# A change to a kernel

A Trainium2 kernel in Tile for eight cores. Each change is traced through the code before it is run; then its result is given, and at the end why.

## The inputs

From the reference program:

~~~python
D_MODEL = 1024
BATCH = 1
SEQ = 256
DEPTH = 2
N_A_LAYERS = DEPTH // 2
N_B_LAYERS = DEPTH - N_A_LAYERS
A_CHUNK = 128
A_GROUPS = 8
A_WIDTH = 2 * D_MODEL
A_GROUP_DIM = A_WIDTH // A_GROUPS
B_HEADS = 16
B_HEAD_DIM = D_MODEL // B_HEADS
B_BLOCK = 256
B_TOPK = 3
B_QCHUNK = 32
N_EXPERTS = 64
TOP_K = 8
N_GROUPS = 8
TOPK_GROUPS = 4
EXPERT_DIM = 256
SHARED_DIM = 256
ROUTED_SCALE = 2.5
MOE_ROW_BLOCK = 128
RMS_EPS = 1e-6
LN_EPS = 1e-5
NEG_INF = -1e30
kernel_name = 'hybrid_gmlp_moba_moe_yoco'
_drawn_inputs = setup_float32
def setup_float32(seed: int = 0) -> dict:
    key = jax.random.key(0)
    ks = jax.random.split(key, 32)
    f32 = jnp.float32
    def nrm(k, shape, s):
        return jax.random.normal(k, shape, f32) * s
    D = D_MODEL
    return {
        'x': nrm(ks[0], (BATCH, SEQ, D), 1.0),
        'c': nrm(ks[1], (BATCH, D), 1.0),
        'ada_w': nrm(ks[2], (DEPTH, D, 6 * D), 0.2 * D ** -0.5),
        'ada_b': nrm(ks[3], (DEPTH, 6 * D), 0.02),
        'norm_mix': 1.0 + nrm(ks[4], (DEPTH, D), 0.02),
        'norm_ffn': 1.0 + nrm(ks[5], (DEPTH, D), 0.02),
        'a_w_in': nrm(ks[6], (N_A_LAYERS, D, 2 * A_WIDTH), D ** -0.5),
        'a_b_in': nrm(ks[7], (N_A_LAYERS, 2 * A_WIDTH), 0.02),
        'a_ln_g': 1.0 + nrm(ks[8], (N_A_LAYERS, A_WIDTH), 0.02),
        'a_ln_b': nrm(ks[9], (N_A_LAYERS, A_WIDTH), 0.02),
        'a_w_s': nrm(ks[10], (N_A_LAYERS, A_GROUPS, A_CHUNK, A_CHUNK), 0.5 * A_CHUNK ** -0.5),
        'a_b_s': 1.0 + nrm(ks[11], (N_A_LAYERS, A_GROUPS, A_CHUNK), 0.02),
        'a_w_out': nrm(ks[12], (N_A_LAYERS, A_WIDTH, D), A_WIDTH ** -0.5),
        'kv_norm': 1.0 + nrm(ks[13], (D,), 0.02),
        'kv_ada_w': nrm(ks[14], (D, 2 * D), 0.2 * D ** -0.5),
        'kv_ada_b': nrm(ks[15], (2 * D,), 0.02),
        'kv_w_k': nrm(ks[16], (D, D), D ** -0.5),
        'kv_w_v': nrm(ks[17], (D, D), D ** -0.5),
        'b_w_q': nrm(ks[18], (N_B_LAYERS, D, D), D ** -0.5),
        'b_w_o': nrm(ks[19], (N_B_LAYERS, D, D), D ** -0.5),
        'moe_router': nrm(ks[20], (DEPTH, D, N_EXPERTS), D ** -0.5),
        'moe_bias': nrm(ks[21], (DEPTH, N_EXPERTS), 0.01),
        'moe_w_gate': nrm(ks[22], (DEPTH, N_EXPERTS, D, EXPERT_DIM), D ** -0.5),
        'moe_w_up': nrm(ks[23], (DEPTH, N_EXPERTS, D, EXPERT_DIM), D ** -0.5),
        'moe_w_down': nrm(ks[24], (DEPTH, N_EXPERTS, EXPERT_DIM, D), EXPERT_DIM ** -0.5),
        'sh_w_gate': nrm(ks[25], (DEPTH, D, SHARED_DIM), D ** -0.5),
        'sh_w_up': nrm(ks[26], (DEPTH, D, SHARED_DIM), D ** -0.5),
        'sh_w_down': nrm(ks[27], (DEPTH, SHARED_DIM, D), SHARED_DIM ** -0.5),
        'final_norm': 1.0 + nrm(ks[28], (D,), 0.02),
    }
def setup_float32(seed=0):
    import zlib
    import numpy as np
    out = dict(_drawn_inputs(seed))
    spreads = {}
    factors = {'norm_mix': 8.0,
     'norm_ffn': 3.374,
     'a_b_in': 8.0,
     'a_ln_g': 8.0,
     'a_ln_b': 8.0,
     'a_b_s': 8.0,
     'kv_norm': 8.0,
     'kv_ada_w': 3.145,
     'kv_ada_b': 8.0,
     'final_norm': 2.739}
    for name, (base, spread) in spreads.items():
        noise = np.random.default_rng([zlib.crc32(name.encode()), seed]).standard_normal(out[name].shape)
        drawn = base * np.exp(spread * noise) if base else spread * noise
        out[name] = __import__('jax').numpy.asarray(drawn.astype(out[name].dtype))
    for name, factor in factors.items():
        out[name] = (out[name] * factor).astype(out[name].dtype)
    return out
def setup_inputs():
    return {k: jnp.asarray(v).astype(jnp.bfloat16) for k, v in setup_float32(0).items()}
~~~

## The kernel

This version passes the check below.

~~~python
from contextlib import ExitStack
from concourse import mybir, bass
BF = mybir.dt.bfloat16
F16 = mybir.dt.float16
F32 = mybir.dt.float32
AF = mybir.ActivationFunctionType
ALU = mybir.AluOpType
AX = mybir.AxisListType
W = ("core_a", "core_b", "hbm")
G = [list(range(8))]
NEXP = 9
def input_shard_spec():
    return {
        "c": (None, W),
        "ada_w": (None, W, None),
        "kv_ada_w": (W, None),
        "a_ln_g": (None, W),
        "a_ln_b": (None, W),
        "a_w_s": (None, W, None, None),
        "a_b_s": (None, W, None),
        "a_w_out": (None, W, None),
        "kv_w_k": (None, W),
        "kv_w_v": (None, W),
        "b_w_q": (None, None, W),
        "b_w_o": (None, W, None),
        "moe_w_gate": (None, W, None, None),
        "moe_w_up": (None, W, None, None),
        "moe_w_down": (None, W, None, None),
        "sh_w_gate": (None, None, W),
        "sh_w_up": (None, None, W),
        "sh_w_down": (None, W, None),
    }
def kernel(tc, ins, outs):
    nc = tc.nc
    es = ExitStack()
    with es:
        cst = es.enter_context(tc.tile_pool(name="cst", bufs=1))
        exp = es.enter_context(tc.tile_pool(name="exp", bufs=NEXP))
        wk = es.enter_context(tc.tile_pool(name="wk", bufs=2))
        ps = es.enter_context(tc.tile_pool(name="ps", bufs=4, space=bass.MemoryType.PSUM))
        pacc = es.enter_context(tc.tile_pool(name="pacc", bufs=1, space=bass.MemoryType.PSUM))
        def T(shape, dt, name):
            return cst.tile(shape, dt, name=name)
        def bank(name):
            return ps.tile([128, 512], F32, name=name, tag="bk")
        def bankh(name, dt=F16):
            return ps.tile([128, 1024], dt, name=name, tag="bk")
        def accs(name):
            return [pacc.tile([128, 512], F32, name=f"{name}{i}", tag=f"acc{i}") for i in range(4)]
        adaA_d = T([128, 8, 16], F32, "adaA_d")
        adaB_d = T([128, 8, 32], F32, "adaB_d")
        adaC_d = T([128, 8, 64], F32, "adaC_d")
        bn_d = T([128, 8, 12], F32, "bn_d")
        wt_d = [T([8, 8, 32], F16, f"wt_d{l}") for l in range(2)]
        XB = T([128, 4, 2048], F16, "XB")
        XD = T([128, 1, 2048], F16, "XD")
        def xv_(t, i):
            return t[:, i, :].rearrange("p (a b) -> p a b", a=8)
        ag_d = [xv_(XB, 0), xv_(XB, 1), xv_(XB, 0)]
        rs_d = [xv_(XB, 2), xv_(XB, 3), xv_(XB, 2), xv_(XD, 0)]
        fin_d = XB[0:32].rearrange("p a b -> p (a b)").bitcast(BF).rearrange("p (r d) -> p r d", r=8)
        shared = [adaA_d, adaB_d, adaC_d, bn_d, *wt_d, XB, XD]
        cc = es.enter_context(tc.collective(replica_groups=G, shared_outs=[t[:] for t in shared], sems=14))
        es.enter_context(tc.manual_schedule())
        semi = iter(cc.sems)
        def xchg(dst, src, **kw):
            s = next(semi)
            inc = cc.remote_dma_broadcast_einops(dst, src, remote_sem=s, **kw)
            cc.wait_inc(s, inc, acquire=[dst])
        def ag(dst, src):
            xchg(dst, src, repeat="R p f -> S p R f")
        def agk(dst, src):
            xchg(dst.rearrange("p k (r t) -> p k r t", r=8), src, repeat="R p k f -> S p k R f")
        def a2a(dst, src):
            xchg(dst, src, rearrange="R p S f -> S p R f")
        SYNC = mybir.DependencyInfo(mybir.DependencyClass.Sync, mybir.DependencyReason.DATA)
        gates = []
        def gate(inst):
            gates.append(inst)
        def bulk(out, in_):
            i = nc.sync.dma_start(out=out, in_=in_)
            for g in gates:
                tc.add_manual_dep(i.ins, g.ins.name, SYNC, reason="pace")
            gates.clear()
            return i
        def warm(n, w=None):
            if n:
                p = bank(f"p_warm{len(warm_n)}")
                warm_n.append(1)
                for j in range(n):
                    nc.tensor.matmul(out=p[:, 0:128], lhsT=onesb[:], rhs=onesb[:], start=True, stop=True)
        warm_n = []
        early = [exp.tile([128, 6144], BF, name=f"early{i}", tag="ex") for i in range(2)]
        adw = exp.tile([128, 6144], BF, name="adw0", tag="ex")
        adw_src = ins["ada_w"][0]
        crow = T([1, 128], BF, "crow")
        bulk(crow[:], ins["c"][:, :])
        xt = early[0][:, 0:2048].rearrange("p (t d) -> p t d", t=2)
        xsrc = ins["x"][0].rearrange("(t p) d -> p t d", p=128)
        bulk(xt[:, 0, :], xsrc[:, 0, :])
        bulk(xt[:, 1, :], xsrc[:, 1, :])
        bulk(adw[:, 0:2048], adw_src[:, 0:2048])
        vec1 = T([128, 128], BF, "vec1")
        bulk(vec1[0:96, :], ins["ada_b"].rearrange("l (r c) -> (l r) c", c=128))
        bulk(vec1[96:112, :], ins["norm_mix"].rearrange("l (r c) -> (l r) c", c=128))
        bulk(vec1[112:128, :], ins["norm_ffn"].rearrange("l (r c) -> (l r) c", c=128))
        pid_sp = nc.sync.partition_id()
        w_in = ins["a_w_in"][0].rearrange("(k p) n -> p k n", p=128)
        winu = early[1][:, 0:2048].rearrange("p (k n) -> p k n", k=8)
        winv = early[1][:, 2048:4096].rearrange("p (k n) -> p k n", k=8)
        wout = early[1][:, 4096:6144].rearrange("p (k n) -> p k n", k=2)
        bvrow = T([1, 256], BF, "bvrow")
        bulk(winv, w_in[:, :, bass.ds(pid_sp * 256 + 2048, 256)])
        bulk(bvrow[:], ins["a_b_in"][:, bass.ds(pid_sp * 256 + 2048, 256)])
        vec2 = T([38, 128], BF, "vec2")
        wsr = T([128, 128], BF, "wsr")
        bsrow = T([1, 128], BF, "bsrow")
        Lb = T([128, 256], BF, "Lb")
        xo = T([32, 1024], BF, "xo")
        rt, mbias, shg, shu, shd = [], [], [], [], []
        for l in range(2):
            rt.append(T([128, 8, 64], BF, f"rt{l}"))
            mbias.append(T([32, 64], BF, f"mb{l}"))
            shg.append(T([128, 8, 32], BF, f"shg{l}"))
            shu.append(T([128, 8, 32], BF, f"shu{l}"))
            shd.append(T([32, 1024], BF, f"shd{l}"))
        def load_moe_small(l):
            bulk(rt[l][:], ins["moe_router"][l].rearrange("(k p) n -> p k n", p=128))
            bulk(mbias[l][:], ins["moe_bias"][l : l + 1, :].broadcast_to([32, 64]))
            bulk(shg[l][:], ins["sh_w_gate"][l].rearrange("(k p) n -> p k n", p=128))
            bulk(shu[l][:], ins["sh_w_up"][l].rearrange("(k p) n -> p k n", p=128))
            bulk(shd[l][:], ins["sh_w_down"][l])
        def load_expert(l, e):
            t = exp.tile([128, 6144], BF, name=f"ex{l}{e}", tag="ex")
            g = t[:, 0:2048].rearrange("p (k f) -> p k f", k=8)
            u = t[:, 2048:4096].rearrange("p (k f) -> p k f", k=8)
            d = t[:, 4096:6144].rearrange("p (f n) -> p f n", f=2)
            bulk(g, ins["moe_w_gate"][l, e].rearrange("(k p) f -> p k f", p=128))
            bulk(u, ins["moe_w_up"][l, e].rearrange("(k p) f -> p k f", p=128))
            bulk(d, ins["moe_w_down"][l, e].rearrange("(f p) n -> p f n", p=128))
            return g, u, d
        ident = T([128, 128], F16, "ident")
        identb = T([128, 128], BF, "identb")
        onesb = T([128, 128], BF, "onesb")
        one_row = T([1, 128], BF, "one_row")
        epsc = T([128, 1], F32, "epsc")
        mhalf = T([128, 2], F32, "mhalf")
        cmask = T([128, 128], BF, "cmask")
        sel = T([8, 8, 128], F16, "sel")
        nc.scalar.preload_act_table(AF.Gelu_apprx_tanh)
        nc.gpsimd.memset(ident[:], 0.0)
        nc.gpsimd.affine_select(out=ident[:], in_=ident[:], compare_op=ALU.not_equal, fill=1.0, base=0, pattern=[[-1, 128]], channel_multiplier=1)
        nc.vector.memset(onesb[:], 1.0)
        nc.vector.memset(one_row[:], 1.0)
        nc.vector.memset(epsc[:], 1e-6)
        nc.vector.memset(mhalf[:], -0.5)
        nc.vector.tensor_copy(out=identb[:], in_=ident[:])
        p = bank("p_c")
        nc.tensor.matmul(out=p[:, 0:1], lhsT=crow[:], rhs=one_row[:, 0:1], start=True, stop=True)
        cth = T([128, 1], F32, "cth")
        ccol = T([128, 1], F32, "ccol")
        csil = T([128, 1], F16, "csil")
        nc.vector.tensor_copy(out=ccol[:], in_=p[:, 0:1])
        nc.scalar.activation(out=cth[:], in_=ccol[:], func=AF.Tanh, scale=0.5)
        nc.vector.tensor_scalar(out=cth[:], in0=cth[:], scalar1=0.5, scalar2=0.5, op0=ALU.mult, op1=ALU.add)
        nc.vector.tensor_mul(out=csil[:], in0=cth[:], in1=ccol[:])
        warm(22)
        po = T([128, 8, 8, 32], F16, "po")
        jv = po[:].rearrange("p a b c -> p (a b c)").bitcast(BF)
        ssx = T([128, 2], F32, "ssx")
        rsx = T([128, 2], F32, "rsx")
        nc.scalar.activation(out=jv[:, 0:1024], in_=xt[:, 0, :], func=AF.Square, accum_out=ssx[:, 0:1])
        nc.vector.scalar_tensor_tensor(out=jv[:, 1024:2048], in0=xt[:, 1, :], scalar=1.0, in1=xt[:, 1, :], op0=ALU.mult, op1=ALU.mult, accum_out=ssx[:, 1:2])
        nc.vector.tensor_scalar(out=rsx[:], in0=ssx[:], scalar1=1.0 / 1024, scalar2=1e-6, op0=ALU.mult, op1=ALU.add)
        nc.gpsimd.tensor_tensor(out=rsx[:], in0=rsx[:], in1=mhalf[:], op=ALU.pow)
        def ada_part(dst_sb, wtile, c0, n, o0=0):
            p = bank(f"p_ada{c0}_{o0}")
            for j in range(n):
                nc.tensor.matmul(out=p[:, j : j + 1], lhsT=wtile[:, (c0 + j) * 128 : (c0 + j + 1) * 128], rhs=csil[:], start=True, stop=True)
            return nc.vector.tensor_copy(out=dst_sb[:, o0 : o0 + n], in_=p[:, 0:n])
        adaA_s = T([128, 16], F32, "adaA_s")
        gate(ada_part(adaA_s, adw, 0, 16))
        ag(adaA_d[:], adaA_s[:])
        bulk(winu, w_in[:, :, bass.ds(pid_sp * 256, 256)])
        bulk(wsr[:], ins["a_w_s"][0, 0])
        bulk(bsrow[:], ins["a_b_s"][0])
        bulk(Lb[:], ins["a_ln_b"][0:1, :].broadcast_to([128, 256]))
        b_in = ins["a_b_in"][0].rearrange("(r c) -> r c", c=128)
        bulk(vec2[36:38, :], b_in[bass.ds(pid_sp * 2, 2), :])
        bulk(vec2[32:34, :], ins["a_ln_g"][0].rearrange("(r c) -> r c", c=128))
        bulk(vec2[34:36, :], ins["a_ln_b"][0].rearrange("(r c) -> r c", c=128))
        bulk(vec2[0:16, :], ins["kv_ada_b"].rearrange("(r c) -> r c", c=128))
        bulk(vec2[16:24, :], ins["kv_norm"].rearrange("(r c) -> r c", c=128))
        bulk(vec2[24:32, :], ins["final_norm"].rearrange("(r c) -> r c", c=128))
        bulk(adw[:, 2048:4096], adw_src[:, 2048:4096])
        dg = T([128, 2, 128], F16, "dg")
        for t in range(2):
            nc.vector.tensor_scalar(out=dg[:, t, :], in0=ident[:], scalar1=rsx[:, t : t + 1], scalar2=None, op0=ALU.mult)
        pv1 = bankh("p_v1", BF)
        nc.tensor.transpose(out=pv1[:, 0:128], in_=vec1[:], identity=identb[:])
        vc = T([128, 166], F32, "vc")
        nc.vector.tensor_copy(out=vc[:, 0:128], in_=pv1[:, 0:128])
        V2 = 128
        px = accs("px")
        def pxv(k):
            return px[k // 2][:, (k % 2) * 256 : (k % 2) * 256 + 256]
        KO = [0, 4, 1, 5, 2, 6, 3, 7]
        for k in KO:
            for t in range(2):
                nc.tensor.matmul(out=pxv(k)[:, t * 128 : (t + 1) * 128], lhsT=xt[:, t, k * 128 : (k + 1) * 128], rhs=dg[:, t, :], start=True, stop=True)
        warm(8)
        mod = T([128, 112], F32, "mod")
        def ada_sum(dst, c0, n, parts):
            t = wk.tile([128, 64], F32, name=f"as{c0}", tag="adas")
            nc.vector.tensor_reduce(out=t[:, 0:n], in_=dst[:].rearrange("p r c -> p c r"), axis=AX.X, op=ALU.add)
            for a, b0, m in parts:
                nc.vector.tensor_add(out=mod[:, c0 + a : c0 + a + m], in0=t[:, a : a + m], in1=vc[:, b0 : b0 + m])
        ada_sum(adaA_d, 0, 16, [(0, 0, 16)])
        Amix = T([128, 8], F32, "Amix")
        nc.vector.scalar_tensor_tensor(out=Amix[:], in0=mod[:, 8:16], scalar=1.0, in1=vc[:, 96:104], op0=ALU.add, op1=ALU.mult)
        h0 = early[0][:, 2048:4096].bitcast(F16).rearrange("p (t d) -> p t d", t=8)
        for k in KO:
            if k < 4:
                nc.vector.tensor_scalar(out=h0[:, k, :], in0=pxv(k), scalar1=Amix[:, k : k + 1], scalar2=mod[:, k : k + 1], op0=ALU.mult, op1=ALU.add)
            else:
                nc.scalar.activation(out=h0[:, k, :], in_=pxv(k), func=AF.Identity, scale=Amix[:, k : k + 1], bias=mod[:, k : k + 1])
        v = T([128, 2, 256], F32, "v")
        bst = T([128, 2, 6], F32, "bst")
        pg = [bank(f"p_gv{t}") for t in range(2)]
        for i, k in enumerate(KO):
            for t in range(2):
                nc.tensor.matmul(out=pg[t][:, 0:256], lhsT=h0[:, k, t * 128 : (t + 1) * 128], rhs=winv[:, k, :], start=(i == 0), stop=False)
        for t in range(2):
            nc.tensor.matmul(out=pg[t][:, 0:256], lhsT=one_row[:], rhs=bvrow[:], start=False, stop=True)
        for t in range(2):
            nc.scalar.activation(out=v[:, t, :], in_=pg[t][:, 0:256], func=AF.Gelu_apprx_tanh)
            gb = nc.vector.bn_stats(out=bst[:, t, :], in_=v[:, t, :])
        ag(bn_d[:], bst[:].rearrange("p a b -> p (a b)"))
        gate(gb)
        bulk(wout, ins["a_w_out"][0].rearrange("(d p) n -> p d n", p=128))
        bulk(adw[:, 4096:6144], adw_src[:, 4096:6144])
        bulk(xo[:], ins["x"][0, bass.ds(pid_sp * 32, 32), :])
        load_moe_small(0)
        nc.tensor.transpose(out=pv1[:, 128:166], in_=vec2[:], identity=identb[0:38, 0:38])
        nc.vector.tensor_copy(out=vc[:, 128:166], in_=pv1[:, 128:166])
        u = T([128, 2, 256], F16, "u")
        for d in range(2):
            p = bank(f"p_gu{d}")
            for k in range(8):
                nc.tensor.matmul(out=p[:, 0:256], lhsT=winu[:, k, d * 128 : (d + 1) * 128], rhs=h0[:, k, :], start=(k == 0), stop=(k == 7))
            nc.scalar.activation(out=u[:, d, :], in_=p[:, 0:256], func=AF.Gelu_apprx_tanh, bias=vc[:, V2 + 36 + d : V2 + 37 + d])
        wT = T([128, 128], BF, "wT")
        p = bankh("p_ws", BF)
        nc.tensor.transpose(out=p[:, 0:128], in_=wsr[:], identity=identb[:])
        nc.vector.tensor_copy(out=wT[:], in_=p[:, 0:128])
        nc.gpsimd.affine_select(out=wT[:], in_=wT[:], compare_op=ALU.is_ge, fill=0.0, base=0, pattern=[[1, 128]], channel_multiplier=-1)
        Cb = T([128, 2, 128], F32, "Cb")
        p = bank("p_cb")
        for d in range(2):
            nc.tensor.matmul(out=p[:, d * 128 : (d + 1) * 128], lhsT=Lb[:, d * 128 : (d + 1) * 128], rhs=wT[:], start=True, stop=False)
            nc.tensor.matmul(out=p[:, d * 128 : (d + 1) * 128], lhsT=one_row[:], rhs=bsrow[:], start=False, stop=True)
        nc.scalar.copy(out=Cb[:].rearrange("p a b -> p (a b)"), in_=p[:, 0:256])
        nc.scalar.preload_act_table(AF.Exp)
        vn = T([128, 2, 256], F16, "vn")
        mv = T([128, 2, 2], F32, "mv")
        rs2 = T([128, 2], F32, "rs2")
        for t in range(2):
            bnc = wk.tile([128, 8, 6], F32, name=f"bnc{t}", tag="bnc")
            nc.vector.tensor_copy(out=bnc[:], in_=bn_d[:, :, t * 6 : (t + 1) * 6])
            nc.vector.bn_aggr(out=mv[:, t, :], in_=bnc[:])
        nc.vector.tensor_scalar(out=rs2[:], in0=mv[:, :, 1], scalar1=1e-5, scalar2=None, op0=ALU.add)
        nc.gpsimd.tensor_tensor(out=rs2[:], in0=rs2[:], in1=mhalf[:], op=ALU.pow)
        for t in range(2):
            nc.vector.tensor_scalar(out=vn[:, t, :], in0=v[:, t, :], scalar1=mv[:, t, 0:1], scalar2=rs2[:, t : t + 1], op0=ALU.subtract, op1=ALU.mult)
        psv = [bank(f"p_sv{d}") for d in range(2)]
        warm(10)
        for t in range(2):
            for d in range(2):
                nc.tensor.matmul(out=psv[d][:, t * 128 : (t + 1) * 128], lhsT=vn[:, t, d * 128 : (d + 1) * 128], rhs=wT[:], start=True, stop=True)
        y = T([128, 2, 256], F16, "y")
        for d in range(2):
            tmp = wk.tile([128, 2, 128], F32, name=f"svt{d}", tag="svt")
            nc.vector.scalar_tensor_tensor(
                out=tmp[:], in0=psv[d][:, 0:256].rearrange("p (a b) -> p a b", a=2), scalar=vc[:, V2 + 32 + d : V2 + 33 + d],
                in1=Cb[:, d : d + 1, :].broadcast_to([128, 2, 128]), op0=ALU.mult, op1=ALU.add)
            nc.vector.tensor_mul(out=y[:, d, :], in0=tmp[:].rearrange("p a b -> p (a b)"), in1=u[:, d, :])
        adaB_s = T([128, 32], F32, "adaB_s")
        gB = ada_part(adaB_s, adw, 16, 32)
        ag(adaB_d[:], adaB_s[:])
        def evac_gate(acc, gcol):
            last = {}
            for D in (0, 2, 1, 3, 4, 6, 5, 7):
                o = po[:, :, D, :]
                i = acc[D // 2][:, (D % 2) * 256 : (D % 2) * 256 + 256].rearrange("p (s t) -> p s t", s=8)
                if (D // 2) % 2 == 0:
                    last[0] = nc.vector.tensor_scalar(out=o, in0=i, scalar1=mod[:, gcol + D : gcol + D + 1], scalar2=None, op0=ALU.mult)
                else:
                    last[1] = nc.scalar.activation(out=o, in_=i, func=AF.Copy, scale=mod[:, gcol + D : gcol + D + 1])
            gate(last[0])
            gate(last[1])
        xT_cur = [None]
        def exchange(dst, i):
            a2a(dst, po[:].rearrange("p s k t -> p s (k t)"))
            return lambda: exchange_sum(dst, i)
        def exchange_sum(dst, i):
            p = bank(f"p_rs{i}")
            for r in range(8):
                nc.tensor.matmul(out=p[:, 0:256], lhsT=ident[:], rhs=dst[:, r, :], start=(r == 0), stop=(r == 7))
            x2 = T([128, 8, 32], F32, f"xT{i}")
            nc.vector.tensor_add(out=x2[:].rearrange("p k t -> p (k t)"), in0=p[:, 0:256], in1=xT_cur[0][:].rearrange("p k t -> p (k t)"))
            xT_cur[0] = x2
        acc = accs("acc_g")
        for d in range(2):
            for D in range(8):
                nc.tensor.matmul(out=acc[D // 2][:, (D % 2) * 256 : (D % 2) * 256 + 256], lhsT=wout[:, d, D * 128 : (D + 1) * 128], rhs=y[:, d, :], start=(d == 0 and D % 2 == 0), stop=(d == 1), skip_group_check=True)
        xT = T([128, 8, 32], F32, "xT")
        p = bankh("p_xo", BF)
        for k in range(8):
            nc.tensor.transpose(out=p[:, k * 32 : (k + 1) * 32], in_=xo[:, k * 128 : (k + 1) * 128], identity=identb[0:32, 0:32])
        ada_sum(adaB_d, 16, 32, [(0, 16, 32)])
        Affn = [T([128, 8], F32, f"Affn{l}") for l in range(2)]
        evac_gate(acc, 16)
        s0 = exchange(rs_d[0], 0)
        nc.vector.tensor_copy(out=xT[:].rearrange("p k t -> p (k t)"), in_=p[:, 0:256])
        nc.vector.scalar_tensor_tensor(out=Affn[0][:], in0=mod[:, 32:40], scalar=1.0, in1=vc[:, 112:120], op0=ALU.add, op1=ALU.mult)
        xT_cur[0] = xT
        nc.gpsimd.memset(sel[:], 0.0)
        nc.gpsimd.affine_select(out=sel[:], in_=sel[:], compare_op=ALU.not_equal, fill=1.0, base=0, pattern=[[-1, 8], [0, 128]], channel_multiplier=1)
        nc.gpsimd.memset(cmask[:], 0.0)
        nc.gpsimd.affine_select(out=cmask[:], in_=cmask[:], compare_op=ALU.is_ge, fill=-1e30, base=0, pattern=[[-1, 128]], channel_multiplier=1)
        w0 = [load_expert(0, 0)]
        def rms_bc(i):
            x = xT_cur[0]
            sq = wk.tile([128, 8, 32], BF, name=f"sq{i}", tag="sq")
            nc.vector.tensor_mul(out=sq[:], in0=x[:], in1=x[:])
            p = bank(f"p_ss{i}")
            for k in range(8):
                nc.tensor.matmul(out=p[:, 0:32], lhsT=onesb[:], rhs=sq[:, k, :], start=(k == 0), stop=(k == 7))
            rs = wk.tile([128, 32], F32, name=f"rs{i}", tag="rsr")
            nc.scalar.activation(out=rs[:], in_=p[:, 0:32], func=AF.Ln, scale=1.0 / 1024, bias=epsc[:])
            nc.scalar.activation(out=rs[:], in_=rs[:], func=AF.Exp, scale=-0.5)
            return rs
        def bck(col):
            return col.unsqueeze(2).broadcast_to([128, 8, 32])
        def norm_mod(i, A, B):
            x = xT_cur[0]
            src = x
            if A is not None:
                src = wk.tile([128, 8, 32], F32, name=f"nm{i}", tag="nm", bufs=1)
                nc.gpsimd.tensor_mul(out=src[:], in0=x[:], in1=bck(A))
            rs = rms_bc(i)
            h = T([128, 8, 32], F16, f"hn{i}")
            rb = rs[:].unsqueeze(1).broadcast_to([128, 8, 32])
            if B is None:
                gate(nc.vector.tensor_mul(out=h[:], in0=src[:], in1=rb))
                return h, None
            t2 = wk.tile([128, 8, 32], F32, name=f"nm2{i}", tag="nm2", bufs=1)
            nc.vector.tensor_mul(out=t2[:], in0=src[:], in1=rb)
            gate(nc.vector.tensor_add(out=h[:], in0=t2[:], in1=bck(B)))
            h32 = wk.tile([128, 8, 32], F32, name=f"h32{i}", tag="h32", bufs=1)
            nc.vector.tensor_add(out=h32[:], in0=t2[:], in1=bck(B))
            return h, h32
        def route(l, h32):
            pr = bank(f"p_rt{l}")
            for k in range(8):
                nc.tensor.matmul(out=pr[0:32, 0:64], lhsT=h32[:, k, :], rhs=rt32[l][:, k, :], start=(k == 0), stop=(k == 7))
            th = T([32, 64], F32, f"th{l}")
            nc.scalar.activation(out=th[:], in_=pr[0:32, 0:64], func=AF.Tanh, scale=0.5)
            c2 = T([32, 64], F32, f"c2{l}")
            s2 = T([32, 64], F32, f"s2{l}")
            nc.vector.tensor_add(out=c2[:], in0=th[:], in1=b2s[l][:])
            nc.gpsimd.tensor_scalar(out=s2[:], in0=th[:], scalar1=1.0, scalar2=None, op0=ALU.add)
            m1 = T([32, 8], F32, f"m1{l}")
            m2 = T([32, 8], F32, f"m2{l}")
            eq = T([32, 8, 8], F32, f"eq{l}")
            c2g = c2[:].rearrange("p (g e) -> p g e", e=8)
            nc.vector.tensor_reduce(out=m1[:], in_=c2g, axis=AX.X, op=ALU.max)
            nc.vector.tensor_tensor(out=eq[:], in0=c2g, in1=m1[:].unsqueeze(2).broadcast_to([32, 8, 8]), op=ALU.is_equal)
            nc.vector.scalar_tensor_tensor(out=eq[:], in0=eq[:], scalar=-1e30, in1=c2g, op0=ALU.mult, op1=ALU.add)
            nc.vector.tensor_reduce(out=m2[:], in_=eq[:], axis=AX.X, op=ALU.max)
            nc.vector.tensor_add(out=m1[:], in0=m1[:], in1=m2[:])
            Wm = T([32, 64], F32, f"Wm{l}")
            mx = T([32, 2, 8], F32, f"mx{l}")
            pen = T([32, 8], F32, f"pen{l}")
            den = T([32, 1], F32, f"den{l}")
            nc.vector.max(out=mx[:, 0, :], in_=m1[:])
            nc.vector.tensor_scalar(out=pen[:], in0=m1[:], scalar1=mx[:, 0, 3:4], scalar2=1.0, op0=ALU.is_ge, op1=ALU.subtract)
            nc.vector.scalar_tensor_tensor(out=c2g, in0=pen[:].unsqueeze(2).broadcast_to([32, 8, 8]), scalar=1e30, in1=c2g, op0=ALU.mult, op1=ALU.add)
            nc.vector.max(out=mx[:, 1, :], in_=c2[:])
            nc.vector.scalar_tensor_tensor(out=Wm[:], in0=c2[:], scalar=mx[:, 1, 7:8], in1=s2[:], op0=ALU.is_ge, op1=ALU.mult, accum_out=den[:])
            nc.vector.reciprocal(out=den[:], in_=den[:])
            Wl = T([32, 64], F16, f"Wl{l}")
            nc.vector.tensor_scalar(out=Wl[:], in0=Wm[:], scalar1=den[:], scalar2=2.5, op0=ALU.mult, op1=ALU.mult)
            return Wl
        def send_w(l, Wl):
            p = bankh(f"p_wt{l}")
            for S in range(8):
                nc.tensor.transpose(out=p[0:8, S * 32 : (S + 1) * 32], in_=Wl[:, S * 8 : (S + 1) * 8], identity=ident[0:32, 0:32])
            wts_s = T([8, 8, 32], F16, f"wts{l}")
            g = nc.vector.tensor_copy(out=wts_s[:].rearrange("p a b -> p (a b)"), in_=p[0:8, 0:256])
            a2a(wt_d[l][:], wts_s[:])
            gate(g)
            return wt_d[l][:].rearrange("p a b -> p (a b)")
        def prep_moe(l):
            nc.gpsimd.tensor_copy(out=rt32[l][:], in_=rt[l][:])
            nc.gpsimd.tensor_scalar(out=b2s[l][:], in0=mbias[l][:], scalar1=2.0, scalar2=1.0, op0=ALU.mult, op1=ALU.add)
        rt32_ = T([128, 8, 64], F32, "rt32")
        rt32 = [rt32_, rt32_]
        b2s = [T([32, 64], F32, f"b2_{l}") for l in range(2)]
        def moe(l, agd, rsd, i, wts, more1, more2):
            h, h32 = norm_mod(i, Affn[l][:], mod[:, 48 * l + 24 : 48 * l + 32])
            agk(agd, h[:])
            hv = agd
            nc.scalar.preload_act_table(AF.Silu)
            more1()
            Wl = route(l, h32)
            p = bank(f"p_sh{l}")
            for j, w in enumerate((shg[l], shu[l])):
                for k in range(8):
                    nc.tensor.matmul(out=p[0:32, j * 256 : (j + 1) * 256], lhsT=w[:, k, :], rhs=hv[:, k], start=(k == 0), stop=(k == 7))
            sga = T([32, 256], F16, f"sga{l}")
            sact = T([32, 256], F16, f"sact{l}")
            nc.scalar.activation(out=sga[:], in_=p[0:32, 0:256], func=AF.Silu)
            nc.vector.tensor_mul(out=sact[:], in0=sga[:], in1=p[0:32, 256:512])
            acc = accs(f"acc{l}")
            Wb = wk.tile([128, 8, 256], F16, name=f"Wb{l}", tag="Wb", bufs=1)
            def gu(e):
                a = wk.tile([128, 2, 256], F16, name=f"a1{l}{e}", tag="a1", bufs=3)
                for f in range(2):
                    pp = bank(f"p_gu{l}{e}{f}")
                    for j in range(2):
                        for k in range(8):
                            nc.tensor.matmul(out=pp[:, j * 256 : (j + 1) * 256], lhsT=wts[e][j][:, k, f * 128 : (f + 1) * 128], rhs=hv[:, k], start=(k == 0), stop=(k == 7))
                    sg = wk.tile([128, 256], F16, name=f"sg{l}{e}{f}", tag="sg")
                    nc.scalar.activation(out=sg[:], in_=pp[:, 0:256], func=AF.Silu)
                    nc.vector.tensor_mul(out=a[:, f, :], in0=sg[:], in1=pp[:, 256:512])
                return a
            def scale(e, a):
                nc.vector.tensor_mul(out=a[:], in0=a[:], in1=Wb[:, e : e + 1, :].broadcast_to([128, 2, 256]))
            def down(e, a):
                for D in range(8):
                    for f in range(2):
                        nc.tensor.matmul(out=acc[D // 2][:, (D % 2) * 256 : (D % 2) * 256 + 256], lhsT=wts[e][2][:, f, D * 128 : (D + 1) * 128], rhs=a[:, f, :], start=False, stop=(e == 7 and f == 1), skip_group_check=True)
            a0 = gu(0)
            WT = send_w(l, Wl)
            more2()
            for D in range(8):
                nc.tensor.matmul(out=acc[D // 2][:, (D % 2) * 256 : (D % 2) * 256 + 256], lhsT=shd[l][:, D * 128 : (D + 1) * 128], rhs=sact[:], start=(D % 2 == 0), stop=False, skip_group_check=True)
            a1 = gu(1)
            for e2 in range(4):
                p = bank(f"p_wb{l}{e2}")
                for j in range(2):
                    nc.tensor.matmul(out=p[:, j * 256 : (j + 1) * 256], lhsT=sel[:, 2 * e2 + j, :], rhs=WT, start=True, stop=True)
                o = Wb[:, 2 * e2 : 2 * e2 + 2, :].rearrange("p a b -> p (a b)")
                if e2 % 2:
                    nc.vector.tensor_copy(out=o, in_=p[:, :])
                else:
                    nc.scalar.copy(out=o, in_=p[:, :])
            scale(0, a0)
            scale(1, a1)
            down(0, a0)
            prev = a1
            for e in range(2, 8):
                nxt = gu(e)
                scale(e, nxt)
                down(e - 1, prev)
                prev = nxt
                if e == 6:
                    mid_hook(l)
            down(7, prev)
            nc.scalar.preload_act_table(AF.Exp)
            evac_gate(acc, 48 * l + 40)
            return exchange(rsd, i)
        prep_moe(0)
        s0()
        later = {}
        def more2():
            for e in range(1, 6):
                w0.append(load_expert(0, e))
            adw1 = exp.tile([128, 6144], BF, name="adw1", tag="ex")
            w0.append(load_expert(0, 6))
            w0.append(load_expert(0, 7))
            bulk(adw1[:, 0:4096], ins["ada_w"][1][:, 0:4096])
            bulk(adw1[:, 4096:6144], ins["ada_w"][1][:, 4096:6144])
            at = exp.tile([128, 6144], BF, name="attw", tag="ex")
            bulk(at[:, 0:2048], ins["kv_ada_w"][:, :])
            for j, (nm, src) in enumerate((("q", ins["b_w_q"][0]), ("k", ins["kv_w_k"]), ("v", ins["kv_w_v"]))):
                t = at[:, 2048 + j * 1024 : 3072 + j * 1024].rearrange("p (k n) -> p k n", k=8)
                bulk(t, src.rearrange("(k p) n -> p k n", p=128))
                later[nm] = t
            bulk(at[:, 5120:6144], ins["b_w_o"][0])
            later["o"] = at[:, 5120:6144]
            later["kv"] = at[:, 0:2048]
            later["ada"] = adw1
            load_moe_small(1)
        Aq = T([128, 8], F32, "Aq")
        Akv = T([128, 8], F32, "Akv")
        B16 = T([128, 16], F16, "B16")
        qb = T([128, 3], F32, "qb")
        wf = {nm: T([128, 8, 128], F16, f"wf{nm}") for nm in "qkv"}
        def mid_hook(l):
            if l:
                return
            adaC_s = T([128, 64], F32, "adaC_s")
            ada_part(adaC_s, later["ada"], 0, 48)
            ada_part(adaC_s, later["kv"], 0, 16, 48)
            ag(adaC_d[:], adaC_s[:])
            ada_sum(adaC_d, 48, 64, [(0, 48, 48), (48, V2, 16)])
            nc.vector.scalar_tensor_tensor(out=Affn[1][:], in0=mod[:, 80:88], scalar=1.0, in1=vc[:, 120:128], op0=ALU.add, op1=ALU.mult)
            nc.vector.scalar_tensor_tensor(out=Aq[:], in0=mod[:, 56:64], scalar=1.0, in1=vc[:, 104:112], op0=ALU.add, op1=ALU.mult)
            nc.vector.scalar_tensor_tensor(out=Akv[:], in0=mod[:, 104:112], scalar=1.0, in1=vc[:, V2 + 16 : V2 + 24], op0=ALU.add, op1=ALU.mult)
            nc.vector.tensor_copy(out=B16[:, 0:8], in_=mod[:, 48:56])
            nc.vector.tensor_copy(out=B16[:, 8:16], in_=mod[:, 96:104])
            for nm, A in (("q", Aq), ("k", Akv), ("v", Akv)):
                nc.gpsimd.tensor_mul(out=wf[nm][:], in0=later[nm], in1=A[:].unsqueeze(2).broadcast_to([128, 8, 128]))
            prep_moe(1)
        s1 = moe(0, ag_d[0], rs_d[1], 1, w0, lambda: None, more2)
        gates_keep = list(gates)
        w1 = [load_expert(1, e) for e in range(8)]
        p = bank("p_qb")
        for j, (nm, b0) in enumerate((("q", 0), ("k", 8), ("v", 8))):
            for k in range(8):
                nc.tensor.matmul(out=p[:, j : j + 1], lhsT=later[nm][:, k, :], rhs=B16[:, b0 + k : b0 + k + 1], start=(k == 0), stop=(k == 7))
        nc.vector.tensor_copy(out=qb[:], in_=p[:, 0:3])
        s1()
        xnn, _ = norm_mod(2, None, None)
        agk(ag_d[1], xnn[:])
        gates.clear()
        xv = ag_d[1]
        qk = {}
        for j, nm in enumerate(("q", "k")):
            p = bank(f"p_{nm}")
            for k in range(8):
                nc.tensor.matmul(out=p[:, 0:256], lhsT=wf[nm][:, k, :], rhs=xv[:, k], start=(k == 0), stop=(k == 7))
            t = T([128, 256], F16, f"{nm}T")
            if j:
                nc.scalar.activation(out=t[:], in_=p[:, 0:256], func=AF.Identity, bias=qb[:, j : j + 1])
            else:
                nc.vector.tensor_scalar(out=t[:], in0=p[:, 0:256], scalar1=qb[:, j : j + 1], scalar2=None, op0=ALU.add)
            qk[nm] = t
        vt = T([128, 2, 128], F16, "vt")
        p = bank("p_vt")
        for t in range(2):
            for k in range(8):
                nc.tensor.matmul(out=p[:, t * 128 : (t + 1) * 128], lhsT=xv[:, k, 128 * t : 128 * t + 128], rhs=wf["v"][:, k, :], start=(k == 0), stop=(k == 7))
        pacc_a = accs("att")
        nmx = T([128, 4], F32, "nmx")
        den = T([128, 4], F32, "dens")
        combos = [(0, 0), (1, 0), (0, 1), (1, 1)]
        Ps, PTs = {}, {}
        for c, (hh, qt) in enumerate(combos):
            n = 128 * (qt + 1)
            sl = slice(hh * 64, hh * 64 + 64)
            pS = pacc_a[c]
            nc.tensor.matmul(out=pS[:, 0:n], lhsT=qk["q"][sl, qt * 128 : (qt + 1) * 128], rhs=qk["k"][sl, 0:n], start=True, stop=False, skip_group_check=True)
            nc.tensor.matmul(out=pS[:, n - 128 : n], lhsT=identb[:], rhs=cmask[:], start=False, stop=True, skip_group_check=True)
            nc.vector.tensor_reduce(out=nmx[:, c : c + 1], in_=pS[:, 0:n], axis=AX.X, op=ALU.max)
            nc.vector.tensor_scalar(out=nmx[:, c : c + 1], in0=nmx[:, c : c + 1], scalar1=-0.125, scalar2=None, op0=ALU.mult)
            P = wk.tile([128, 256], F16, name=f"P{c}", tag="P", bufs=4)
            nc.scalar.activation(out=P[:, 0:n], in_=pS[:, 0:n], func=AF.Exp, scale=0.125, bias=nmx[:, c : c + 1], accum_out=den[:, c : c + 1])
            Ps[c] = P
        nc.scalar.copy(out=vt[:].rearrange("p a b -> p (a b)"), in_=p[:, 0:256])
        po_o = bank("p_oT")
        for c, (hh, qt) in enumerate(combos):
            n = 128 * (qt + 1)
            P = Ps[c]
            nc.vector.reciprocal(out=den[:, c : c + 1], in_=den[:, c : c + 1])
            nc.vector.tensor_scalar(out=P[:, 0:n], in0=P[:, 0:n], scalar1=den[:, c : c + 1], scalar2=None, op0=ALU.mult)
            pt = bankh(f"p_pt{c}")
            for j in range(qt + 1):
                nc.tensor.transpose(out=pt[:, j * 128 : (j + 1) * 128], in_=P[:, j * 128 : (j + 1) * 128], identity=ident[:])
            PT = wk.tile([128, 256], F16, name=f"PT{c}", tag="PT", bufs=4)
            if c % 2:
                nc.scalar.copy(out=PT[:, 0:n], in_=pt[:, 0:n])
            else:
                nc.vector.tensor_copy(out=PT[:, 0:n], in_=pt[:, 0:n])
            PTs[c] = PT
        for c, (hh, qt) in enumerate(combos):
            sl = slice(hh * 64, hh * 64 + 64)
            for j in range(qt + 1):
                nc.tensor.matmul(out=po_o[sl, qt * 128 : (qt + 1) * 128], lhsT=vt[:, j, sl], rhs=PTs[c][:, j * 128 : (j + 1) * 128], start=(j == 0), stop=(j == qt), skip_group_check=True)
        oT = T([128, 256], F16, "oT")
        nc.vector.tensor_scalar(out=oT[:], in0=po_o[:, 0:256], scalar1=qb[:, 2:3], scalar2=None, op0=ALU.add)
        acc = accs("acc_o")
        for D in range(8):
            nc.tensor.matmul(out=acc[D // 2][:, (D % 2) * 256 : (D % 2) * 256 + 256], lhsT=later["o"][:, D * 128 : (D + 1) * 128], rhs=oT[:], start=True, stop=True)
        evac_gate(acc, 48 + 16)
        gates.clear()
        exchange(rs_d[2], 2)()
        s3 = moe(1, ag_d[2], rs_d[3], 3, w1, gates.clear, gates.clear)
        gates.clear()
        s3()
        o, _ = norm_mod(4, vc[:, V2 + 24 : V2 + 32], None)
        p = bankh("p_fin")
        for k in range(8):
            nc.tensor.transpose(out=p[0:32, k * 128 : (k + 1) * 128], in_=o[:, k, :], identity=ident[:])
        ob = T([32, 1024], BF, "ob")
        nc.vector.tensor_copy(out=ob[:], in_=p[0:32, :])
        ag(fin_d, ob[:])
        nc.sync.dma_start(out=outs[0][0].rearrange("(r p) d -> p r d", p=32), in_=fin_d)
~~~

## The check

Each version is built for the chip and then run in the instruction-level simulator with its race detector on. The run must end, and the outputs must be finite and agree with the reference within bounds. A version can fail by a data race, a semaphore race, a deadlock, NaN or inf, wrong values, a read of memory that it has not written, or a refusal by the build. The simulator fills memory that was never written with NaN and refuses most reads of bytes that still belong to an earlier tile. Tile gives a tile its slot at its first write; tiles of one tag take their slots in the order in which the code first writes them, while other ready work may be reordered; a deadlock over slots is found when the kernel is built.

## Change 1, to the kernel above

~~~diff
--- before.py
+++ after.py
@@ -130,15 +130,40 @@
             bulk(shg[l][:], ins["sh_w_gate"][l].rearrange("(k p) n -> p k n", p=128))
             bulk(shu[l][:], ins["sh_w_up"][l].rearrange("(k p) n -> p k n", p=128))
             bulk(shd[l][:], ins["sh_w_down"][l])
-        def load_expert(l, e):
-            t = exp.tile([128, 6144], BF, name=f"ex{l}{e}", tag="ex")
-            g = t[:, 0:2048].rearrange("p (k f) -> p k f", k=8)
-            u = t[:, 2048:4096].rearrange("p (k f) -> p k f", k=8)
-            d = t[:, 4096:6144].rearrange("p (f n) -> p f n", f=2)
-            bulk(g, ins["moe_w_gate"][l, e].rearrange("(k p) f -> p k f", p=128))
-            bulk(u, ins["moe_w_up"][l, e].rearrange("(k p) f -> p k f", p=128))
-            bulk(d, ins["moe_w_down"][l, e].rearrange("(f p) n -> p f n", p=128))
-            return g, u, d
+        later = {}
+        wts = [[], []]
+        def stream():
+            for l in range(2):
+                for e in range(8):
+                    if l == 0 and e == 5:
+                        adw1 = exp.tile([128, 6144], BF, name="adw1", tag="ex")
+                        later["ada"] = adw1
+                    t = exp.tile([128, 6144], BF, name=f"ex{l}{e}", tag="ex")
+                    g = t[:, 0:2048].rearrange("p (k f) -> p k f", k=8)
+                    u = t[:, 2048:4096].rearrange("p (k f) -> p k f", k=8)
+                    d = t[:, 4096:6144].rearrange("p (f n) -> p f n", f=2)
+                    wts[l].append((g, u, d))
+                    yield bulk(g, ins["moe_w_gate"][l, e].rearrange("(k p) f -> p k f", p=128))
+                    yield bulk(u, ins["moe_w_up"][l, e].rearrange("(k p) f -> p k f", p=128))
+                    yield bulk(d, ins["moe_w_down"][l, e].rearrange("(f p) n -> p f n", p=128))
+                if l == 0:
+                    yield bulk(adw1[:, 0:2048], ins["ada_w"][1][:, 0:2048])
+                    yield bulk(adw1[:, 2048:4096], ins["ada_w"][1][:, 2048:4096])
+                    yield bulk(adw1[:, 4096:6144], ins["ada_w"][1][:, 4096:6144])
+                    at = exp.tile([128, 6144], BF, name="attw", tag="ex")
+                    later["kv"] = at[:, 0:2048]
+                    yield bulk(at[:, 0:2048], ins["kv_ada_w"][:, :])
+                    for j, (nm, src) in enumerate((("q", ins["b_w_q"][0]), ("k", ins["kv_w_k"]), ("v", ins["kv_w_v"]))):
+                        t = at[:, 2048 + j * 1024 : 3072 + j * 1024].rearrange("p (k n) -> p k n", k=8)
+                        later[nm] = t
+                        yield bulk(t, src.rearrange("(k p) n -> p k n", p=128))
+                    later["o"] = at[:, 5120:6144]
+                    yield bulk(at[:, 5120:6144], ins["b_w_o"][0])
+                    load_moe_small(1)
+        st = stream()
+        def feed(n):
+            for _ in range(n):
+                next(st, None)
         ident = T([128, 128], F16, "ident")
         identb = T([128, 128], BF, "identb")
         onesb = T([128, 128], BF, "onesb")
@@ -164,7 +189,7 @@
         nc.scalar.activation(out=cth[:], in_=ccol[:], func=AF.Tanh, scale=0.5)
         nc.vector.tensor_scalar(out=cth[:], in0=cth[:], scalar1=0.5, scalar2=0.5, op0=ALU.mult, op1=ALU.add)
         nc.vector.tensor_mul(out=csil[:], in0=cth[:], in1=ccol[:])
-        warm(22)
+        warm(30)
         po = T([128, 8, 8, 32], F16, "po")
         jv = po[:].rearrange("p a b c -> p (a b c)").bitcast(BF)
         ssx = T([128, 2], F32, "ssx")
@@ -208,7 +233,6 @@
         for k in KO:
             for t in range(2):
                 nc.tensor.matmul(out=pxv(k)[:, t * 128 : (t + 1) * 128], lhsT=xt[:, t, k * 128 : (k + 1) * 128], rhs=dg[:, t, :], start=True, stop=True)
-        warm(8)
         mod = T([128, 112], F32, "mod")
         def ada_sum(dst, c0, n, parts):
             t = wk.tile([128, 64], F32, name=f"as{c0}", tag="adas")
@@ -237,10 +261,11 @@
             gb = nc.vector.bn_stats(out=bst[:, t, :], in_=v[:, t, :])
         ag(bn_d[:], bst[:].rearrange("p a b -> p (a b)"))
         gate(gb)
+        bulk(adw[:, 4096:6144], adw_src[:, 4096:6144])
         bulk(wout, ins["a_w_out"][0].rearrange("(d p) n -> p d n", p=128))
-        bulk(adw[:, 4096:6144], adw_src[:, 4096:6144])
         bulk(xo[:], ins["x"][0, bass.ds(pid_sp * 32, 32), :])
         load_moe_small(0)
+        feed(2)
         nc.tensor.transpose(out=pv1[:, 128:166], in_=vec2[:], identity=identb[0:38, 0:38])
         nc.vector.tensor_copy(out=vc[:, 128:166], in_=pv1[:, 128:166])
         u = T([128, 2, 256], F16, "u")
@@ -260,14 +285,12 @@
             nc.tensor.matmul(out=p[:, d * 128 : (d + 1) * 128], lhsT=Lb[:, d * 128 : (d + 1) * 128], rhs=wT[:], start=True, stop=False)
             nc.tensor.matmul(out=p[:, d * 128 : (d + 1) * 128], lhsT=one_row[:], rhs=bsrow[:], start=False, stop=True)
         nc.scalar.copy(out=Cb[:].rearrange("p a b -> p (a b)"), in_=p[:, 0:256])
-        nc.scalar.preload_act_table(AF.Exp)
+        nc.scalar.preload_act_table_set("natural_log_exp_and_others")
         vn = T([128, 2, 256], F16, "vn")
         mv = T([128, 2, 2], F32, "mv")
         rs2 = T([128, 2], F32, "rs2")
         for t in range(2):
-            bnc = wk.tile([128, 8, 6], F32, name=f"bnc{t}", tag="bnc")
-            nc.vector.tensor_copy(out=bnc[:], in_=bn_d[:, :, t * 6 : (t + 1) * 6])
-            nc.vector.bn_aggr(out=mv[:, t, :], in_=bnc[:])
+            nc.vector.bn_aggr(out=mv[:, t, :], in_=bn_d[:, :, t * 6 : (t + 1) * 6])
         nc.vector.tensor_scalar(out=rs2[:], in0=mv[:, :, 1], scalar1=1e-5, scalar2=None, op0=ALU.add)
         nc.gpsimd.tensor_tensor(out=rs2[:], in0=rs2[:], in1=mhalf[:], op=ALU.pow)
         for t in range(2):
@@ -301,14 +324,19 @@
         xT_cur = [None]
         def exchange(dst, i):
             a2a(dst, po[:].rearrange("p s k t -> p s (k t)"))
-            return lambda: exchange_sum(dst, i)
-        def exchange_sum(dst, i):
-            p = bank(f"p_rs{i}")
-            for r in range(8):
-                nc.tensor.matmul(out=p[:, 0:256], lhsT=ident[:], rhs=dst[:, r, :], start=(r == 0), stop=(r == 7))
-            x2 = T([128, 8, 32], F32, f"xT{i}")
-            nc.vector.tensor_add(out=x2[:].rearrange("p k t -> p (k t)"), in0=p[:, 0:256], in1=xT_cur[0][:].rearrange("p k t -> p (k t)"))
-            xT_cur[0] = x2
+            def total():
+                p = bank(f"p_rs{i}")
+                nc.tensor.matmul(out=p[:, 0:256], lhsT=ident32[:], rhs=xT_cur[0][:].rearrange("p k t -> p (k t)"), start=True, stop=False)
+                for r in range(8):
+                    nc.tensor.matmul(out=p[:, 0:256], lhsT=ident[:], rhs=dst[:, r, :], start=False, stop=(r == 7))
+                x2 = T([128, 8, 32], F32, f"xT{i}")
+                nc.vector.tensor_copy(out=x2[:].rearrange("p k t -> p (k t)"), in_=p[:, 0:256])
+                xT_cur[0] = x2
+                xps[0] = p
+            return total
+        xps = [None]
+        ident32 = T([128, 128], F32, "ident32")
+        nc.vector.tensor_copy(out=ident32[:], in_=ident[:])
         acc = accs("acc_g")
         for d in range(2):
             for D in range(8):
@@ -328,11 +356,11 @@
         nc.gpsimd.affine_select(out=sel[:], in_=sel[:], compare_op=ALU.not_equal, fill=1.0, base=0, pattern=[[-1, 8], [0, 128]], channel_multiplier=1)
         nc.gpsimd.memset(cmask[:], 0.0)
         nc.gpsimd.affine_select(out=cmask[:], in_=cmask[:], compare_op=ALU.is_ge, fill=-1e30, base=0, pattern=[[-1, 128]], channel_multiplier=1)
-        w0 = [load_expert(0, 0)]
+        feed(4)
         def rms_bc(i):
             x = xT_cur[0]
             sq = wk.tile([128, 8, 32], BF, name=f"sq{i}", tag="sq")
-            nc.vector.tensor_mul(out=sq[:], in0=x[:], in1=x[:])
+            nc.scalar.activation(out=sq[:].rearrange("p k t -> p (k t)"), in_=xps[0][:, 0:256], func=AF.Square)
             p = bank(f"p_ss{i}")
             for k in range(8):
                 nc.tensor.matmul(out=p[:, 0:32], lhsT=onesb[:], rhs=sq[:, k, :], start=(k == 0), stop=(k == 7))
@@ -407,7 +435,7 @@
         rt32_ = T([128, 8, 64], F32, "rt32")
         rt32 = [rt32_, rt32_]
         b2s = [T([32, 64], F32, f"b2_{l}") for l in range(2)]
-        def moe(l, agd, rsd, i, wts, more1, more2):
+        def moe(l, agd, rsd, i, more1, more2):
             h, h32 = norm_mod(i, Affn[l][:], mod[:, 48 * l + 24 : 48 * l + 32])
             agk(agd, h[:])
             hv = agd
@@ -430,7 +458,7 @@
                     pp = bank(f"p_gu{l}{e}{f}")
                     for j in range(2):
                         for k in range(8):
-                            nc.tensor.matmul(out=pp[:, j * 256 : (j + 1) * 256], lhsT=wts[e][j][:, k, f * 128 : (f + 1) * 128], rhs=hv[:, k], start=(k == 0), stop=(k == 7))
+                            nc.tensor.matmul(out=pp[:, j * 256 : (j + 1) * 256], lhsT=wts[l][e][j][:, k, f * 128 : (f + 1) * 128], rhs=hv[:, k], start=(k == 0), stop=(k == 7))
                     sg = wk.tile([128, 256], F16, name=f"sg{l}{e}{f}", tag="sg")
                     nc.scalar.activation(out=sg[:], in_=pp[:, 0:256], func=AF.Silu)
                     nc.vector.tensor_mul(out=a[:, f, :], in0=sg[:], in1=pp[:, 256:512])
@@ -440,7 +468,7 @@
             def down(e, a):
                 for D in range(8):
                     for f in range(2):
-                        nc.tensor.matmul(out=acc[D // 2][:, (D % 2) * 256 : (D % 2) * 256 + 256], lhsT=wts[e][2][:, f, D * 128 : (D + 1) * 128], rhs=a[:, f, :], start=False, stop=(e == 7 and f == 1), skip_group_check=True)
+                        nc.tensor.matmul(out=acc[D // 2][:, (D % 2) * 256 : (D % 2) * 256 + 256], lhsT=wts[l][e][2][:, f, D * 128 : (D + 1) * 128], rhs=a[:, f, :], start=False, stop=(e == 7 and f == 1), skip_group_check=True)
             a0 = gu(0)
             WT = send_w(l, Wl)
             more2()
@@ -468,31 +496,11 @@
                 if e == 6:
                     mid_hook(l)
             down(7, prev)
-            nc.scalar.preload_act_table(AF.Exp)
+            nc.scalar.preload_act_table_set("natural_log_exp_and_others")
             evac_gate(acc, 48 * l + 40)
             return exchange(rsd, i)
         prep_moe(0)
         s0()
-        later = {}
-        def more2():
-            for e in range(1, 6):
-                w0.append(load_expert(0, e))
-            adw1 = exp.tile([128, 6144], BF, name="adw1", tag="ex")
-            w0.append(load_expert(0, 6))
-            w0.append(load_expert(0, 7))
-            bulk(adw1[:, 0:4096], ins["ada_w"][1][:, 0:4096])
-            bulk(adw1[:, 4096:6144], ins["ada_w"][1][:, 4096:6144])
-            at = exp.tile([128, 6144], BF, name="attw", tag="ex")
-            bulk(at[:, 0:2048], ins["kv_ada_w"][:, :])
-            for j, (nm, src) in enumerate((("q", ins["b_w_q"][0]), ("k", ins["kv_w_k"]), ("v", ins["kv_w_v"]))):
-                t = at[:, 2048 + j * 1024 : 3072 + j * 1024].rearrange("p (k n) -> p k n", k=8)
-                bulk(t, src.rearrange("(k p) n -> p k n", p=128))
-                later[nm] = t
-            bulk(at[:, 5120:6144], ins["b_w_o"][0])
-            later["o"] = at[:, 5120:6144]
-            later["kv"] = at[:, 0:2048]
-            later["ada"] = adw1
-            load_moe_small(1)
         Aq = T([128, 8], F32, "Aq")
         Akv = T([128, 8], F32, "Akv")
         B16 = T([128, 16], F16, "B16")
@@ -514,9 +522,8 @@
             for nm, A in (("q", Aq), ("k", Akv), ("v", Akv)):
                 nc.gpsimd.tensor_mul(out=wf[nm][:], in0=later[nm], in1=A[:].unsqueeze(2).broadcast_to([128, 8, 128]))
             prep_moe(1)
-        s1 = moe(0, ag_d[0], rs_d[1], 1, w0, lambda: None, more2)
-        gates_keep = list(gates)
-        w1 = [load_expert(1, e) for e in range(8)]
+        s1 = moe(0, ag_d[0], rs_d[1], 1, lambda: feed(4), lambda: feed(24 - 10 + 8))
+        feed(100)
         p = bank("p_qb")
         for j, (nm, b0) in enumerate((("q", 0), ("k", 8), ("v", 8))):
             for k in range(8):
@@ -587,7 +594,7 @@
         evac_gate(acc, 48 + 16)
         gates.clear()
         exchange(rs_d[2], 2)()
-        s3 = moe(1, ag_d[2], rs_d[3], 3, w1, gates.clear, gates.clear)
+        s3 = moe(1, ag_d[2], rs_d[3], 3, gates.clear, gates.clear)
         gates.clear()
         s3()
         o, _ = norm_mod(4, vc[:, V2 + 24 : V2 + 32], None)
~~~

### Trace

1. Hunks in order.
 - `load_expert` becomes the generator `stream()` with `feed(n)`. It touches tag `ex` (9 slots), the dict `later`, the list `wts` and the call `load_moe_small(1)`, which writes `rt[1]`, `mbias[1]`, `shg[1]`, `shu[1]`, `shd[1]`.
 - `warm(22)` becomes `warm(30)`, and `warm(8)` goes (tag `bk`).
 - The loads of `adw[:, 4096:6144]` and `wout` swap; `feed(2)` follows `load_moe_small(0)`.
 - `preload_act_table(AF.Exp)` becomes a preload of the set `natural_log_exp_and_others`, twice.
 - `bn_aggr` reads `bn_d` directly; the `bnc` copy is gone.
 - `exchange` gains `total()`, with a matmul through `ident32` ([128,128] F32), and `xps[0]` keeps the PSUM tile.
 - `feed(4)` replaces `w0`; `rms_bc` squares from `xps[0]` on ScalarE.
 - `moe` loses `wts` as an argument; `more1` is `feed(4)`, `more2` is `feed(24 - 10 + 8)`, and `feed(100)` follows `moe(0, ...)`.

2. Slots of `ex`. Is there a cycle? The code first writes `early0`, `adw0`, `early1`, then ex00 to ex05: 3 + 6 = 9 tiles, so all 9 slots are taken. `adw1` is created at `e == 5` but first written after ex07.
 - The sequence goes on ex06, ex07, adw1, attw, ex10 to ex17. In release order ex06, ex07 and adw1 follow early0, adw0 and early1, and attw follows ex00.
 - The early tiles end with the `h0` and `wout` matmuls, and `adw0` ends with `ada_part(adaB_s, adw, 16, 32)`; all are issued before layer 0's `moe`.
 - attw waits for `down(0, a0)`. That needs ex00 and `Wb`, whose `a2a` is in `send_w`, before `more2()`. Nothing it needs is queued behind attw.
 - ex10 to ex14 follow ex01 to ex05, ex15 follows adw1, whose last reader is `ada_part(adaC_s, later["ada"], 0, 48)` in `mid_hook(0)`, and ex16 and ex17 follow ex06 and ex07. No cycle appears.

3. Presence of names and weights. `gu(0)` reads `wts[0][0]`. `feed(2)` issues its g and u, and the first trip of the next `feed(4)` issues d. That feed's other three trips load all of ex01. `more1` loads ex02 and the g part of ex03. `more2()` comes before `gu(1)` and the expert loop, so `wts[0][2]` to `wts[0][7]` exist in time. Layer 1 reads `wts[1]`, filled by `feed(100)` before `moe(1, ...)`.

4. The count of the generator, by hand. Each `next` runs up to the following `yield`, and `load_moe_small(1)` is not itself a yield.
 - l = 0 experts: 8 × 3 = 24 yields.
 - adw1: three, to number 27. `kv_ada_w`: 28. q, k, v: 29, 30, 31. `yield bulk(at[:, 5120:6144], ins["b_w_o"][0])`: 32.
 - `load_moe_small(1)` executes only when number 33 is asked for, on the way to ex10's gate load.
 - The trips before the end of `moe(0, ...)` are 2 + 4 + 4 + 22 = 32. The constant 24 − 10 + 8 is 22: fourteen remaining expert loads plus eight for adw1, kv, q, k, v and o.
 - The generator is therefore suspended at the `b_w_o` yield when `more2` returns, and the five small loads of layer 1 have not been issued.

5. Does anything read those five tiles before `feed(100)`? In `moe(0, ...)` the loop `for e in range(2, 8)` calls `mid_hook(0)` at e = 6, and that ends with `prep_moe(1)`:
 - `nc.gpsimd.tensor_copy(out=rt32[l][:], in_=rt[l][:])` with l = 1 reads all of `rt[1]`.
 - `nc.gpsimd.tensor_scalar(out=b2s[l][:], in0=mbias[l][:], ...)` reads `mbias[1]`.
 The only writers of either are the first two `bulk` lines of `load_moe_small(1)`. They are traced in trip 1 of `feed(100)`, after `moe(0, ...)` has returned.
 The reads thus stand before the first writes in program order. Dependency tracking can make the later DMA wait for the read; it cannot turn that into a read after write. `early`, `vec1` or another live tile is no substitute, since these are their own names in pool `cst`.
 The replaced `more2` called `load_moe_small(1)` directly, inside layer 0 and before e = 6. The order changed here.

6. Could a later load repair it? `prep_moe(1)` is called once only. `route(1, h32)` uses `rt32[1]` and `b2s[1]`, so both remain derived from unwritten bytes, which the simulator fills with NaN. The read itself comes first, in the middle of layer 0. `shg[1]`, `shu[1]` and `shd[1]` are read only in `moe(1, ...)`, after `feed(100)`, so they close.

7. `bn_aggr` on `bn_d[:, :, t * 6 : (t + 1) * 6]`: `xchg` waits with `acquire=[dst]`, and `ag(bn_d[:], ...)` wrote all 8 × 12 values. The operand is [128, 8, 6] with a row step of 12 elements, in SBUF and FP32. Whether this instruction accepts the step of 12 is not printed, and the Trainium skill does not say; a doubt of small weight.

8. `total()`: the F32 identity matmul starts the group with `start=True` over columns 0:256, then eight F16 matmuls add with `start=False`. One group occupies its own bank tile, so no other `first_mm` clears its bits. `ident32` is written before the first call of `total()`, and `xT_cur[0] = xT` stands before `s0()`. F32 operands on TensorE are already used in `route`. Growth is 512 B for `ident32`, less the removed `bnc` buffers of 2 × 192 B.

9. `rms_bc` reads `xps[0][:, 0:256]` on ScalarE while `tensor_copy` on VectorE reads the same bank. The Trainium skill's PSUM page says two engines reading one bank and quadrant collide. The language's bank tracker serializes such a pair within a tensor, and both go through one tile. Between `total()` and the square no four other `bk` tiles are written. `Square` is a cheap function, and table loads are normally placed before each activation in need of one. This closes.

10. Swapped loads and warm-up. The `adw` and `wout` destinations do not overlap, and gates attach to whichever `bulk` comes next, which only paces. `warm(30)` writes columns 0:128 of one bank and nothing reads it.

11. Weighing. The fault of steps 4 and 5 is certain on every schedule: `rt[1]` and `mbias[1]` are read in `mid_hook(0)` and first written by the 33rd trip. The forecast is a refused read of never-written memory. NaN on the way is the alternative if that read goes unreported, and a build refusal is possible if the builder rejects a tile that has no slot. The stride of `bn_aggr` ranks far below.

Verdict before the run: it reads memory that it has not written, or goes out of bounds (chance of passing: 3 in 100).

### Result

The version read memory that it had not written, or went out of bounds.

~~~text
concourse.bass_interp.WorkerFailure: Worker process crashed during simulation: 2 (exit code 1), 3 (exit code 1), 4 (exit code 1), 5 (exit code 1)
Worker 2 raised RuntimeError: Attempt to read data for sbuf tensor rt1_149 (id: 30) accessed memory that's uninitialized
(The other workers' errors are in this exception's `raised`, and on stderr.)
~~~

## Trying a fix

Steps 4 and 5 found this fault: `rt1_149` in the message is `rt[1]`, read by `prep_moe(1)` in `mid_hook(0)`. The small loads must run within trip 32, so they go between the `b_w_o` load and its yield; that also covers `mbias[1]` and requests no ex10 load early.

~~~diff
--- before.py
+++ after.py
@@ -159,6 +159,7 @@
                         yield bulk(t, src.rearrange("(k p) n -> p k n", p=128))
                     later["o"] = at[:, 5120:6144]
-                    yield bulk(at[:, 5120:6144], ins["b_w_o"][0])
+                    bulk(at[:, 5120:6144], ins["b_w_o"][0])
                     load_moe_small(1)
+                    yield
         st = stream()
         def feed(n):
~~~

The 32 trips now end after all five small loads, so `rt[1]` and `mbias[1]` are written before `mid_hook(0)` reads them. The loads queue behind attw, whose slot needs `down(0, a0)`, and that stands before e = 6, so no cycle arises. The yield count and space are unchanged. What remains is a later fault that the first hid, in layer 1, in `total()` or in the values; that risk is small. Chance of passing: 88 in 100.

The patched version passed the check.

The run confirms that layer 1's small loads, issued within trip 32, close the read of `rt[1]`; the patched version was not run on a chip. The patch cures the fault and gives up nothing of the change: the bare `yield` keeps 32 yields, and `feed` discards the yielded value. One more trip in `more2` would also reach the call, but would request ex10's gate load early. No run tested the other hunks alone.

## Why change 1 failed

A statement after a generator's yield runs only at the next request, and a read traced ahead of the first write gets no dependency on it. The rule comes from Python; the old `more2` called the loads directly. A chip would be harmed too: `rt32[1]` (one tile with `rt32[0]`) and `b2s[1]` get their layer 1 values only in `prep_moe(1)`, so `route(1, h32)` would use whatever bytes stood there (not run).

The trace in hindsight. Steps 4 and 5 decided it.

Step 9's "no four other `bk` tiles are written" is true: after each `total()` nothing else takes `bk` before the square. Step 2's count of nine tiles holds.

Step 7 left the stride open as a small doubt; the patched version keeps that `bn_aggr` and passes, which settles it for the simulator. The slot order, `total()` and the `xps[0]` read pass there likewise. The run showed no second fault.

To carry over. When loads move into a generator fed by counts, remember that statements after a yield run only on the next request: a load needs one request more than the yields before it, and at least that many must be made before its first reader.
